# A change to a kernel

A Trainium2 kernel in Tile. Each change is traced through the code before it is run; then its result is given, and at the end why.

## The inputs

From the reference program:

~~~python
D_MODEL = 1024
BATCH = 1
SEQ = 1024
DEPTH = 2
DEC_BATCH = 8
DEC_SEQ = 1
PAST_LEN = 1024
PAGE_SIZE = 128
N_META = 16
N_A = DEPTH // 2
N_B = DEPTH - N_A
POOL_WINDOWS = (2, 4, 8, 16)
N_POOL_GROUPS = len(POOL_WINDOWS)
POOL_GC = D_MODEL // N_POOL_GROUPS
MAX_POOL = max(POOL_WINDOWS)
POOL_STATE = MAX_POOL - 1
HEAD_DIM = 64
N_HEADS = D_MODEL // HEAD_DIM
N_KV_HEADS = 4
GROUP = N_HEADS // N_KV_HEADS
KV_DIM = N_KV_HEADS * HEAD_DIM
WINDOW = 128
BLOCK = 128
ATTN_SCALE = HEAD_DIM ** -0.5
D_FF = 2816
CONV_W = 3
ALPHA = (2.0 * DEPTH) ** 0.25
BETA = (8.0 * DEPTH) ** -0.25
LN_EPS = 1e-5
NEG = -1e30
kernel_name = "yoco_pool_swa_sink_convffn_step"
_drawn_inputs = setup_inputs
def setup_inputs(seed: int = 0) -> dict:
    key = jax.random.key(seed)
    ks = jax.random.split(key, 26)
    nrm = jax.random.normal
    f32 = jnp.float32
    kv_col_scale = jnp.concatenate([jnp.ones((KV_DIM,), f32), jnp.full((KV_DIM,), BETA, f32)])
    return {
        "x_prompt": nrm(ks[0], (BATCH, SEQ, D_MODEL), f32),
        "x_sample": nrm(ks[1], (DEC_BATCH, DEC_SEQ, D_MODEL), f32),
        "state_pool": nrm(ks[2], (N_A, DEC_BATCH, POOL_STATE, D_MODEL), f32),
        "state_conv": nrm(ks[3], (DEPTH, DEC_BATCH, CONV_W - 1, D_FF), f32),
        "state_k_win": nrm(ks[4], (DEC_BATCH, WINDOW, N_KV_HEADS, HEAD_DIM), f32),
        "state_v_win": nrm(ks[5], (DEC_BATCH, WINDOW, N_KV_HEADS, HEAD_DIM), f32),
        "meta_tokens": nrm(ks[6], (N_META, D_MODEL), f32),
        "pool_w": nrm(ks[7], (N_A, N_POOL_GROUPS, POOL_GC, POOL_GC), f32) * (POOL_GC ** -0.5) * BETA,
        "pool_scale": 1.0 + 0.1 * nrm(ks[8], (N_A, D_MODEL), f32),
        "w_kv": nrm(ks[9], (D_MODEL, 2 * KV_DIM), f32) * (D_MODEL ** -0.5) * kv_col_scale,
        "b_kv": 0.02 * nrm(ks[10], (2 * KV_DIM,), f32),
        "attn_w_q": nrm(ks[11], (N_B, D_MODEL, N_HEADS * HEAD_DIM), f32) * (D_MODEL ** -0.5),
        "attn_b_q": 0.02 * nrm(ks[12], (N_B, N_HEADS * HEAD_DIM), f32),
        "attn_sinks": 0.5 * nrm(ks[13], (N_B, N_HEADS), f32),
        "attn_w_o": nrm(ks[14], (N_B, N_HEADS * HEAD_DIM, D_MODEL), f32) * ((N_HEADS * HEAD_DIM) ** -0.5) * BETA,
        "attn_b_o": 0.02 * nrm(ks[15], (N_B, D_MODEL), f32),
        "ffn_w_in": nrm(ks[16], (DEPTH, D_MODEL, 2 * D_FF), f32) * (D_MODEL ** -0.5),
        "ffn_conv_w": nrm(ks[17], (DEPTH, CONV_W, D_FF), f32) * (CONV_W ** -0.5),
        "ffn_conv_b": 0.02 * nrm(ks[18], (DEPTH, D_FF), f32),
        "ffn_w_out": nrm(ks[19], (DEPTH, D_FF, D_MODEL), f32) * (D_FF ** -0.5) * BETA,
        "ln_mix_g": 1.0 + 0.05 * nrm(ks[20], (DEPTH, D_MODEL), f32),
        "ln_mix_b": 0.02 * nrm(ks[21], (DEPTH, D_MODEL), f32),
        "ln_ffn_g": 1.0 + 0.05 * nrm(ks[22], (DEPTH, D_MODEL), f32),
        "ln_ffn_b": 0.02 * nrm(ks[23], (DEPTH, D_MODEL), f32),
    }
def setup_inputs(seed=0):
    import zlib
    import numpy as np
    out = dict(_drawn_inputs(seed))
    spreads = {}
    factors = {'meta_tokens': 4.21,
     'attn_b_q': 64.0,
     'attn_sinks': 41.341,
     'attn_b_o': 3.982,
     'ffn_conv_b': 8.0}
    for name, (base, spread) in spreads.items():
        noise = np.random.default_rng([zlib.crc32(name.encode()), seed]).standard_normal(out[name].shape)
        drawn = base * np.exp(spread * noise) if base else spread * noise
        out[name] = __import__('jax').numpy.asarray(drawn.astype(out[name].dtype))
    for name, factor in factors.items():
        out[name] = (out[name] * factor).astype(out[name].dtype)
    return out
~~~

## The kernel

This version passes the check below.

~~~python
from contextlib import ExitStack, nullcontext
import concourse.bass as bass
import concourse.tile as tile
from concourse import mybir
from concourse._compat import with_exitstack
F32 = mybir.dt.float32
F32R = mybir.dt.float32r
AF = mybir.ActivationFunctionType
ALU = mybir.AluOpType
AX = mybir.AxisListType
P = 128
D = 1024
KT = D // P
SEQ = 1024
NMETA = 16
NS = 8
DFF = 2816
NF = DFF // P
ALPHA = 2.0 ** 0.5
EPS = 1e-5
NEG = -1e30
WINDOWS = (2, 4, 8, 16)
HALO = 16
CH = (2, 3, 3)
NCH = len(CH)
BLK0 = [sum(CH[:i]) for i in range(NCH)]
WP = [n * P for n in CH]
LEAD = [NMETA + NS] + [0] * (NCH - 1)
WX = [WP[i] + LEAD[i] for i in range(NCH)]
MOFF = NMETA - 2
NV = NS + 2
C_PSC = 0
C_LN = C_PSC + 8
C_CV = C_LN + 64
C_BQ = C_CV + 2 * 4 * NF
C_BK = C_BQ + 8
C_BO = C_BK + 2
NCOL = C_BO + 8
C_XS = 0
C_IC = C_XS + 8 * NS
C_SP = C_IC + 4 * NMETA
NCOL0 = C_SP + 4 * NS * 3
def r32(ap):
    return ap.bitcast(F32)
@with_exitstack
def trunk_kernel(ctx: ExitStack, tc: tile.TileContext, ins: dict, outs: dict):
    nc = tc.nc
    pool = ctx.enter_context(tc.tile_pool(name="sb", bufs=1))
    psum = ctx.enter_context(tc.tile_pool(name="ps", bufs=1, space=bass.MemoryType.PSUM))
    def bank(name, tag="mm"):
        return psum.tile([P, 512], F32, tag=tag, bufs=6 if tag == "mm" else 2, name=name)
    def tmp(shape, name, dt=F32):
        return pool.tile(shape, dt, tag="tmp", bufs=8, name=name)
    def ltmp(shape, name, dt=F32):
        return pool.tile(shape, dt, tag="lt", bufs=5, name=name)
    def tiny(shape, name):
        return pool.tile(shape, F32, tag="tiny", bufs=6, name=name)
    def hslot(shape, name, dt=F32R):
        return pool.tile(shape, dt, tag="h", bufs=12, name=name)
    cols = pool.tile([P, NCOL], F32, name="cols")
    ident = pool.tile([P, P], F32, name="ident")
    mask = pool.tile([P, 2, 256], F32, name="mask")
    nsink = pool.tile([P, 16], F32, name="nsink")
    sinkv = pool.tile([P, 2], F32, name="sinkv")
    ones = pool.tile([P, P], F32R, name="ones")
    epsc = pool.tile([P, 1], F32, name="epsc")
    cr = pool.tile([P, NF, NCH, 2], F32, name="carry")
    gs = pool.tile([P, NF, NS], F32, name="gs")
    pre = pool.tile([P, NF, NS], F32, name="pre")
    kb0 = pool.tile([P, 2, NMETA + NS], F32, name="kb0")
    q32 = pool.tile([P, 8, NV], F32, name="q32")
    def xh_tile(c, m, name, dt=F32R):
        return pool.tile([P, WX[c]], dt, tag=f"xh{c}_{m}", name=f"{name}{c}_{m}")
    xh = [[xh_tile(c, m, "xh") for m in range(KT)] for c in range(NCH)]
    xl = [pool.tile([P, KT, WX[c]], F32R, name=f"xl{c}") for c in range(NCH)]
    def col(i):
        return cols[:, i:i + 1]
    def load_w(src, name, tag="w", pieces=1, w=None):
        raw = pool.tile([P, 1024], F32, tag="raw", bufs=2, name=f"raw_{name}")
        nc.sync.dma_start(raw, src)
        if w is None:
            w = pool.tile([P, 2, 1024], F32R, tag=tag, bufs={"w": 4, "wo": 2}.get(tag, 1), name=f"w_{name}")
        n = 1024 // pieces
        for i in range(pieces):
            s = slice(i * n, (i + 1) * n)
            nc.scalar.copy(w[:, 0, s], raw[:, s])
            nc.gpsimd.tensor_tensor(w[:, 1, s], raw[:, s], r32(w[:, 0, s]), ALU.subtract)
        return w
    halves = tc.dram_tile([4, P, 2, 1024], F32, name="halves")
    def split_ahead():
        srcs = [ins["wk"][i] for i in range(2)] + [ins["wv"][:, 1024 * i:1024 * (i + 1)] for i in range(2)]
        for i, src in enumerate(srcs):
            for a, e in ((0, 384), (384, 768), (768, 1024)):
                lo = ltmp([P, e - a], f"sl{i}_{a}", F32R)
                nc.sync.dma_start(r32(lo), src[:, a:e])
                hi = ltmp([P, e - a], f"sh{i}_{a}", F32R)
                nc.scalar.copy(hi, r32(lo))
                nc.gpsimd.tensor_tensor(lo, r32(lo), r32(hi), ALU.subtract)
                nc.sync.dma_start(halves[i][:, 0, a:e], r32(hi))
                nc.sync.dma_start(halves[i][:, 1, a:e], r32(lo))
                yield
    def load_halves(i, name):
        w = pool.tile([P, 2, 1024], F32R, tag="w", bufs=4, name=f"w_{name}")
        nc.sync.dma_start(r32(w), halves[i])
        return w
    def mm3(out, wts, movs):
        n = len(wts)
        for k in range(n):
            (wh, wl), (mh, ml) = wts[k], movs[k]
            nc.tensor.matmul(out, lhsT=wh, rhs=mh, start=(k == 0), stop=False)
            nc.tensor.matmul(out, lhsT=wh, rhs=ml, start=False, stop=False)
            nc.tensor.matmul(out, lhsT=wl, rhs=mh, start=False, stop=(k == n - 1))
    def wparts(w, nk=KT):
        return [(w[:, 0, k * P:(k + 1) * P], w[:, 1, k * P:(k + 1) * P]) for k in range(nk)]
    def xparts(c, c0, c1):
        return [(xh[c][k][:, c0:c1], xl[c][:, k, c0:c1]) for k in range(KT)]
    def colsum(parts, W, name, on_pe, own=False, split=False, pairs=False, step=KT):
        ps = bank(f"ps_{name}", "ln")[:, :W]
        if on_pe:
            n = KT // 2 if pairs else KT
            for k in range(n):
                if pairs:
                    t = hslot([P, W], f"pr{k}_{name}", F32)
                    (nc.gpsimd if k < n // 2 else nc.vector).tensor_tensor(t, parts(2 * k), parts(2 * k + 1), ALU.add)
                else:
                    t = parts(k)
                nc.tensor.matmul(ps, lhsT=r32(ones), rhs=t, start=(k == 0), stop=(k == n - 1))
            return ps
        s = [None, None]
        for m in range(0, KT, 2):
            i = m // 2 % 2
            a, b = parts(m), parts(m + 1)
            eng = nc.vector if split and i else nc.gpsimd
            if s[i] is None:
                s[i] = a if own else ltmp([P, W], f"s{i}_{name}")
                eng.tensor_tensor(s[i], a, b, ALU.add)
            else:
                eng.tensor_tensor(s[i], s[i], a, ALU.add)
                eng.tensor_tensor(s[i], s[i], b, ALU.add)
            if (m + 2) % step == 0 and m + 2 < KT:
                yield
        s, s1 = s
        nc.gpsimd.tensor_tensor(s, s, s1, ALU.add)
        sh = ltmp([P, W], f"sh_{name}", F32R)
        sl = ltmp([P, W], f"sl_{name}", F32R)
        nc.scalar.copy(sh, s)
        nc.vector.tensor_tensor(sl, s, r32(sh), ALU.subtract)
        nc.tensor.matmul(ps, lhsT=ones, rhs=sh, start=True, stop=False)
        nc.tensor.matmul(ps, lhsT=ones, rhs=sl, start=False, stop=True)
        return ps
    def exp_tables():
        tc.keep_in_program_order(nc.scalar.preload_act_table_set("natural_log_exp_and_others"))
    marks = []
    def layer_norm(*args, **kw):
        for _ in ln_steps(*args, **kw):
            pass
    def ln_steps(z, W, lni, c, xo, name, out=None, on_pe=False, on_pool=(), lnexp=False, split=False, fin=False):
        again = isinstance(z, list)
        if not again:
            zt, z = z, [z[:, m, :] for m in range(KT)]
        mu = yield from colsum(lambda m: z[m], W, "mu" + name, on_pe, split=split, pairs=fin)
        yield
        def sq(m):
            zm = z[m]
            d = nc.vector.tensor_tensor(zm, zm, mu, ALU.subtract)
            if m == KT - 1:
                marks.append(d.ins)
            t = (hslot if fin else ltmp)([P, W], f"sq_{name}_{m}", F32)
            nc.scalar.activation(t, zm, AF.Square)
            return t
        var = yield from colsum(sq, W, "var" + name, on_pe, own=True, split=split, step=2 if again else KT)
        yield
        rstd = ltmp([P, W], f"rstd_{name}")
        if lnexp:
            nc.scalar.activation(rstd, var, AF.Ln, bias=epsc)
            nc.scalar.activation(rstd, rstd, AF.Exp, scale=-0.5)
        else:
            nc.scalar.activation(rstd, var, AF.Sqrt, bias=epsc)
            nc.vector.reciprocal(rstd, rstd)
        yield
        for m in range(KT):
            g, b = col(C_LN + 16 * lni + m), col(C_LN + 16 * lni + 8 + m)
            zm = z[m]
            y = ltmp([P, W], f"y_{name}_{m}") if again else zm
            if m in on_pool:
                nc.gpsimd.tensor_tensor(y, zm, rstd, ALU.mult)
                zm = y
                if again:
                    xh[c][m] = xh_tile(c, m, "xa")
                if fin:
                    nc.gpsimd.tensor_scalar(zm, zm, g, b, ALU.mult, ALU.add)
                else:
                    nc.scalar.activation(zm, zm, AF.Identity, bias=b, scale=g)
                if out is None:
                    h, l = xh[c][m][:, xo:xo + W], xl[c][:, m, xo:xo + W]
                    nc.scalar.copy(h, zm)
                    nc.gpsimd.tensor_tensor(l, zm, r32(h), ALU.subtract)
            else:
                nc.vector.scalar_tensor_tensor(y, zm, g, rstd, ALU.mult, ALU.mult)
                zm = y
                if again:
                    xh[c][m] = xh_tile(c, m, "xa")
                if out is not None:
                    nc.scalar.activation(zm, zm, AF.Identity, bias=b)
                else:
                    h, l = xh[c][m][:, xo:xo + W], xl[c][:, m, xo:xo + W]
                    nc.scalar.activation(h, zm, AF.Identity, bias=b)
                    nc.vector.scalar_tensor_tensor(l, zm, b, r32(h), ALU.add, ALU.subtract)
            if m % 2 == 1:
                if out is not None:
                    nc.sync.dma_start(out[:, m - 1:m + 1, :], zt[:, m - 1:m + 1, :])
                yield
    def acc_tile(c, W, name):
        return pool.tile([P, KT, W], F32, tag=f"acc{c}", name=name)
    def pool_raw(c, g):
        Wr = HALO + WP[c]
        r0 = NMETA + BLK0[c] * P
        raw = pool.tile([P, 2, Wr], F32, tag="wo" if g == 3 else "raw", bufs=2, name=f"praw{c}_{g}")
        nc.sync.dma_start(raw, ins["xq"][:, 2 * g:2 * g + 2, r0:r0 + Wr])
        return raw
    W0 = HALO + NMETA + WP[0]
    raw0 = pool.tile([P, KT, W0], F32, tag="acc1", name="raw0")
    pw = [hslot([P, 2, 2, P], f"pw{g}", F32) for g in range(4)]
    cols0 = ltmp([P, NCOL0], "cols0")
    spt = tmp([P, 4, NS, 15], "spt")
    for k0, k1 in ((0, 2), (6, 8)):
        nc.sync.dma_start(raw0[:, k0:k1], ins["xq"][:, k0:k1, :W0])
        if k0 == 0:
            nc.sync.dma_start(cols0, ins["cols0"])
            nc.sync.dma_start(pw[0], ins["pw"][:, :512])
            nc.sync.dma_start(pw[1], ins["pw"][:, 512:1024])
    nc.sync.dma_start(cols, ins["cols"])
    nc.sync.dma_start(raw0[:, 2:6], ins["xq"][:, 2:6, :W0])
    nc.sync.dma_start(spt, ins["sp"])
    nc.sync.dma_start(pw[2], ins["pw"][:, 1024:1536])
    nc.sync.dma_start(pw[3], ins["pw"][:, 1536:])
    xst = cols0[:, C_XS:C_XS + 8 * NS].rearrange("p (k s) -> p k s", s=NS)
    invc = cols0[:, C_IC:C_IC + 4 * NMETA].rearrange("p (g t) -> p g t", g=4)
    spl = cols0[:, C_SP:C_SP + 12 * NS].rearrange("p (k s r) -> p k s r", s=NS, r=3)
    nc.vector.memset(r32(ones), 1.0 / D)
    nc.vector.memset(epsc, EPS)
    def pool_chunk(c):
        W = WX[c]
        z = acc_tile(c, W, f"zp{c}")
        Ws = WP[c] + (NMETA if c == 0 else 0)
        p0 = HALO + Ws - WP[c]
        if c == 0:
            dsm = ltmp([P, KT, NS], "dsm")
        raws, curs, last = {}, {}, {}
        def sums(g):
            raws[g] = raw0[:, 2 * g:2 * g + 2, :] if c == 0 else pool_raw(c, g)
            for kk in range(2):
                k = 2 * g + kk
                mk = hslot if c and g == 3 else tmp
                bufs = [mk([P, HALO + Ws], f"pt{i}_{c}_{k}", F32) for i in range(1 if g == 0 else 2)]
                cur, sh, lo, i = raws[g][:, kk, :], 1, 0, 0
                while sh < WINDOWS[g]:
                    lo += sh
                    eng = nc.gpsimd if g == 3 or sh == 4 else nc.vector
                    eng.tensor_tensor(bufs[i][:, lo:], cur[:, lo:], cur[:, lo - sh:HALO + Ws - sh], ALU.add)
                    cur, sh, i = bufs[i], sh * 2, 1 - i
                curs[k] = cur
        def rest(g):
            w, raw = WINDOWS[g], raws[g]
            dt = hslot([P, 2, W], f"pd{c}_{g}", F32)
            ks = slice(2 * g, 2 * g + 2)
            for kk in range(2):
                x, cur = raw[:, kk, :], curs[2 * g + kk]
                if c == 0:
                    nc.vector.tensor_tensor(dt[:, kk, :NMETA], cur[:, HALO:HALO + NMETA], invc[:, g, :], ALU.mult)
                    nc.vector.tensor_tensor(dt[:, kk, :NMETA], dt[:, kk, :NMETA], x[:, HALO:HALO + NMETA], ALU.subtract)
                last[g] = nc.vector.scalar_tensor_tensor(dt[:, kk, LEAD[c]:], cur[:, p0:], 1.0 / w, x[:, p0:], ALU.mult, ALU.subtract).ins
            if c == 0:
                if w == 2:
                    nc.vector.tensor_tensor(dsm[:, ks], spl[:, ks, :, 2], xst[:, ks], ALU.add)
                else:
                    st = spl[:, ks] if g == 1 else spt[:, 2 * g - 4:2 * g - 2, :, 16 - w:]
                    nc.vector.tensor_reduce(dsm[:, ks], st, AX.X, ALU.add)
                    nc.vector.tensor_tensor(dsm[:, ks], dsm[:, ks], xst[:, ks], ALU.add)
                nc.vector.scalar_tensor_tensor(dt[:, :, NMETA:NMETA + NS], dsm[:, ks], 1.0 / w, xst[:, ks], ALU.mult, ALU.subtract)
            yield
            nc.scalar.mul(z[:, ks, LEAD[c]:], raw[:, :, p0:], ALPHA)
            if c == 0:
                nc.scalar.mul(z[:, ks, :NMETA], raw[:, :, HALO:HALO + NMETA], ALPHA)
                nc.scalar.mul(z[:, ks, NMETA:NMETA + NS], xst[:, ks], ALPHA)
            for e in range(2):
                m = 2 * g + e
                ps = bank(f"pp{c}_{m}")[:, :W]
                for kk in range(2):
                    nc.tensor.matmul(ps, lhsT=pw[g][:, kk, e, :], rhs=dt[:, kk, :], start=(kk == 0), stop=(kk == 1))
                nc.vector.scalar_tensor_tensor(z[:, m, :], ps, col(C_PSC + m), z[:, m, :], ALU.mult, ALU.add)
        sums(3)
        for g in range(4):
            with tc.issue_after(last[g - 1]) if c == 0 and g else nullcontext():
                if g < 3:
                    sums(g)
                r = rest(g)
                next(r)
            next(r, 0)
        return z
    def cvc(L, j, f):
        return C_CV + (L * 4 + j) * NF + f
    def ffn_pre(L):
        st = pool.tile([P, NF, 2, NS], F32, tag="tmp", bufs=8, name=f"st{L}")
        nc.sync.dma_start(st, ins["sc"][L])
        def bc(j):
            return cols[:, cvc(L, j, 0):cvc(L, j, 0) + NF].rearrange("p (f o) -> p f o", o=1).broadcast_to([P, NF, NS])
        nc.gpsimd.tensor_tensor(pre, st[:, :, 0, :], bc(0), ALU.mult)
        nc.gpsimd.tensor_tensor(pre, pre, bc(3), ALU.add)
        nc.gpsimd.tensor_tensor(st[:, :, 1, :], st[:, :, 1, :], bc(1), ALU.mult)
        nc.gpsimd.tensor_tensor(pre, pre, st[:, :, 1, :], ALU.add)
    silu = []
    def ffn(L, first_w):
        gx0 = [0 if L == 0 or c else MOFF for c in range(NCH)]
        ux0 = [0 if L == 0 or c else NMETA for c in range(NCH)]
        lead = [WX[c] - ux0[c] - WP[c] for c in range(NCH)]
        UW = [WX[c] - ux0[c] for c in range(NCH)]
        wg, wu = first_w
        hts, wos, acc = {}, {}, {}
        def ffn1(f, c, wg, wu):
            W, WG, n = UW[c], WX[c] - gx0[c], WP[c]
            pg = bank(f"pg{L}_{f}_{c}")[:, :WG]
            mm3(pg, wparts(wg), xparts(c, gx0[c], WX[c]))
            pu = bank(f"pu{L}_{f}_{c}")[:, :W]
            mm3(pu, wparts(wu), xparts(c, ux0[c], WX[c]))
            w0, w1, w2, b = (col(cvc(L, j, f)) for j in range(4))
            ct = tmp([P, W], f"c{L}_{f}_{c}")
            if c == 0 and L == 0:
                ns = NMETA + n
                g = tmp([P, 2 + ns], f"g{L}_{f}_{c}")
                nc.gpsimd.memset(g[:, 0:2], 0.0)
                nc.scalar.copy(g[:, 2:2 + NMETA], pg[:, :NMETA])
                nc.scalar.copy(gs[:, f, :], pg[:, NMETA:NMETA + NS])
                nc.scalar.copy(g[:, 2 + NMETA:], pg[:, NMETA + NS:])
                t1 = tmp([P, ns], f"t{L}_{f}_{c}")
                nc.gpsimd.tensor_scalar(t1, g[:, 0:ns], w0, b, ALU.mult, ALU.add)
                nc.vector.scalar_tensor_tensor(t1, g[:, 1:1 + ns], w1, t1, ALU.mult, ALU.add)
                nc.vector.scalar_tensor_tensor(ct[:, :NMETA], g[:, 2:2 + NMETA], w2, t1[:, :NMETA], ALU.mult, ALU.add)
                nc.vector.scalar_tensor_tensor(ct[:, NMETA + NS:], g[:, 2 + NMETA:], w2, t1[:, NMETA:], ALU.mult, ALU.add)
            else:
                ns = n
                g = tmp([P, 2 + n], f"g{L}_{f}_{c}")
                if c == 0:
                    nc.scalar.copy(g[:, 0:2], pg[:, 0:2])
                    nc.scalar.copy(gs[:, f, :], pg[:, 2:2 + NS])
                else:
                    nc.gpsimd.tensor_copy(g[:, 0:2], cr[:, f, c - 1, :])
                nc.scalar.copy(g[:, 2:], pg[:, WG - n:])
                cc = ct[:, lead[c]:]
                nc.gpsimd.tensor_scalar(cc, g[:, 0:n], w0, b, ALU.mult, ALU.add)
                nc.vector.scalar_tensor_tensor(cc, g[:, 1:1 + n], w1, cc, ALU.mult, ALU.add)
                nc.vector.scalar_tensor_tensor(cc, g[:, 2:], w2, cc, ALU.mult, ALU.add)
            nc.gpsimd.tensor_copy(cr[:, f, c, :], g[:, ns:ns + 2])
            if c == 0:
                nc.vector.scalar_tensor_tensor(ct[:, lead[0] - NS:lead[0]], gs[:, f, :], w2, pre[:, f, :], ALU.mult, ALU.add)
            silu.append(nc.scalar.activation(ct, ct, AF.Silu).ins)
            nc.vector.tensor_tensor(ct, ct, pu, ALU.mult)
            ht = hslot([P, 2, W], f"h{L}_{f}_{c}")
            nc.scalar.copy(ht[:, 0, :], ct)
            nc.vector.tensor_tensor(ht[:, 1, :], ct, r32(ht[:, 0, :]), ALU.subtract)
            hts[f, c] = ht
        def ffn2(gi, c):
            fs = (2 * gi, 2 * gi + 1)
            W = UW[c]
            if gi == 0:
                acc[c] = acc_tile(c, W, f"acc{L}_{c}")
            for m in range(KT):
                ps = bank(f"po{L}_{gi}_{c}_{m}")[:, :W]
                wts = [(wos[f][:, 0, m * P:(m + 1) * P], wos[f][:, 1, m * P:(m + 1) * P]) for f in fs]
                mm3(ps, wts, [(hts[f, c][:, 0, :], hts[f, c][:, 1, :]) for f in fs])
                a = acc[c][:, m, :]
                if gi == 0:
                    h, l = r32(xh[c][m][:, ux0[c]:]), r32(xl[c][:, m, ux0[c]:])
                    nc.vector.scalar_tensor_tensor(a, h, ALPHA, ps, ALU.mult, ALU.add)
                    nc.vector.scalar_tensor_tensor(a, l, ALPHA, a, ALU.mult, ALU.add)
                else:
                    nc.vector.tensor_tensor(a, a, ps, ALU.add)
        def ffn2_last(gi, c):
            f0, f1 = 2 * gi, 2 * gi + 1
            W, n, done = UW[c], 4, {}
            def part(m, f, start):
                if start:
                    done[m] = bank(f"po{L}_{gi}_{c}_{m}")[:, :W]
                ms = slice(m * P, (m + 1) * P)
                ht = hts[f, c]
                for i, (s, t) in enumerate(((0, 0), (0, 1), (1, 0))):
                    nc.tensor.matmul(done[m], lhsT=wos[f][:, s, ms], rhs=ht[:, t, :], start=(start and i == 0), stop=(not start and i == 2))
            for m in range(n):
                part(m, f0, True)
            for m in range(KT):
                if m >= n:
                    part(m, f0, True)
                part(m, f1, False)
                nc.vector.tensor_tensor(acc[c][:, m, :], acc[c][:, m, :], done[m], ALU.add)
        def ffn_ln(c):
            o0 = 0 if c == 0 else NS + BLK0[c] * P
            fin = L == 1 and c == NCH - 1
            return ln_steps(acc[c], UW[c], 2 * L + 1, c, ux0[c], f"f{L}{c}", out=outs["yT"][:, :, o0:o0 + UW[c]] if L == 1 else None,
                            on_pe=fin, on_pool=(6, 7), lnexp=c >= NCH - 2, split=True, fin=fin)
        def load_wo(f, tag="wo"):
            wos[f] = load_w(ins["wout"][L, f], f"wo{L}_{f}", tag)
        def load_in(f, tag="w"):
            return load_w(ins["win"][L, f], f"g{L}_{f}", tag), load_w(ins["win"][L, NF + f], f"u{L}_{f}", tag)
        win = {0: first_w, 1: load_in(1), 2: load_in(2, "wo")}
        for c in range(NCH):
            for f in range(3):
                ffn1(f, c, *win[f])
        win[3] = load_in(3)
        load_wo(0)
        load_wo(1)
        gi = 0
        ahead = split_ahead() if L == 0 else iter(())
        for f in range(3, NF - 2):
            win[f + 1] = load_in(f + 1)
            for c in range(NCH):
                ffn1(f, c, *win[f])
                if c == 1 and f > 4:
                    with tc.issue_after(silu[-1]):
                        next(ahead, 0)
            if f == 3 or f % 2 == 0:
                for c in range(NCH):
                    ffn2(gi, c)
                gi += 1
                load_wo(2 * gi)
                load_wo(2 * gi + 1)
        win[NF - 1] = load_in(NF - 1)
        lns = []
        for c in range(NCH):
            ffn1(NF - 2, c, *win[NF - 2])
            if c == 0:
                for cc in range(NCH):
                    ffn2(gi, cc)
                load_wo(NF - 2)
                load_wo(NF - 1)
            ffn1(NF - 1, c, *win[NF - 1])
            if c == NCH - 1:
                exp_tables()
                for _ in lns[0]:
                    if L == 1:
                        break
            ffn2_last(gi + 1, c)
            lns = lns + [ffn_ln(c)]
            if c == NCH - 2:
                for _ in range(2):
                    next(lns[-1])
            else:
                if L == 1 and c == NCH - 1:
                    next(lns[1])
                    next(lns[1])
                    with tc.issue_after(marks[-1]):
                        for _ in lns[0]:
                            pass
                for _ in lns[-1]:
                    pass
                lns = []
        nc.sync.dma_start(outs["ncp"][L], cr[:, :, NCH - 1, :])
        nc.sync.dma_start(outs["ncs"][L], gs)
    first = None
    exp_tables()
    for c in range(NCH):
        z = pool_chunk(c)
        layer_norm(z, WX[c], 0, c, 0, f"m0{c}", on_pe=(c < 2), on_pool=(6, 7), lnexp=True)
        if c == 1:
            first = (load_w(ins["win"][0, 0], "g0_0"), load_w(ins["win"][0, NF], "u0_0"))
            ffn_pre(0)
    for t, n in ((ident, "ident"), (mask, "mask"), (nsink, "sinkb")):
        nc.sync.dma_start(t, ins[n])
    nc.sync.dma_start(sinkv[:80], ins["sinkv"])
    nc.gpsimd.tensor_scalar(nsink, nsink, -1.0, None, ALU.mult)
    ffn(0, first)
    nc.sync.dma_start(outs["npp"], ins["xtail"])
    nc.sync.dma_start(outs["nps"][:, :14 * D], ins["spn"][:, D:])
    nc.sync.dma_start(outs["nps"][:, 14 * D:], ins["xsn"])
    nc.sync.dma_start(outs["nco"], ins["sco"])
    nc.sync.dma_start(outs["kold"], ins["kn"][:, 256:])
    nc.sync.dma_start(outs["vold"], ins["vn"][:, 256:])
    KS = [pool.tile([P, 2, 9 * P], F32R, tag="wo", bufs=2, name=f"KS{c}") for c in range(2)]
    V0 = pool.tile([P, 1 + CH[0], 2, 256], F32R, tag="acc0", name="V0")
    V1 = pool.tile([P, 8 - CH[0], 2, 256], F32R, tag="acc2", name="V1")
    def vblk(b):
        return V0[:, b] if b <= CH[0] else V1[:, b - 1 - CH[0]]
    bvb = hslot([P, 256], "bvb", F32)
    nc.sync.dma_start(bvb, ins["bv"])
    wk = [load_halves(i, f"wk{i}") for i in range(2)]
    wv = [load_halves(2 + i, f"wv{i}") for i in range(2)]
    for i in range(2):
        nc.gpsimd.memset(r32(KS[i][:, :, :P]), 0.0)
    nc.gpsimd.memset(r32(V0[:, 0]), 0.0)
    def proj_k(c, i):
        ps = bank(f"pk{c}_{i}")[:, :WX[c]]
        mm3(ps, wparts(wk[i]), xparts(c, 0, WX[c]))
        b = col(C_BK + i)
        if c == 0:
            n0 = LEAD[0]
            nc.scalar.activation(kb0[:, i, :n0], ps[:, :n0], AF.Identity, bias=b)
        d0 = P + BLK0[c] * P
        segs = [(LEAD[c], WX[c], d0)] + ([(0, LEAD[0], 0)] if c == 0 else [])
        for a, e, o in segs:
            for hf in range(2):
                rs, os_ = slice(64 * hf, 64 * hf + 64), slice(64 - 64 * hf, 128 - 64 * hf)
                hi = KS[i][rs, hf, o:o + e - a]
                nc.scalar.activation(hi, ps[rs, a:e], AF.Identity, bias=b[rs])
                nc.vector.scalar_tensor_tensor(KS[i][os_, hf, o:o + e - a], ps[rs, a:e], b[rs], r32(hi), ALU.add, ALU.subtract)
        if c == NCH - 1:
            kt = tmp([P, P], f"kout{i}")
            nc.scalar.activation(kt, ps[:, WX[c] - P:], AF.Identity, bias=b)
            nc.sync.dma_start(outs["kp"][:, i, :], kt)
    vb0 = ltmp([P, 256], "vb0")
    def proj_v(c):
        blks = ([(0, 0, LEAD[0])] if c == 0 else []) + [(1 + BLK0[c] + j, LEAD[c] + j * P, P) for j in range(CH[c])]
        for bi, x0, M in blks:
            ps = bank(f"pv{bi}")
            n = 0
            for k in range(KT):
                w = wv[k // 4]
                ws = slice((k % 4) * 256, (k % 4 + 1) * 256)
                for xx, s in ((xh[c][k], 0), (xl[c][:, k], 0), (xh[c][k], 1)):
                    nc.tensor.matmul(ps[:M, :256], lhsT=xx[:, x0:x0 + M], rhs=w[:, s, ws], start=(n == 0), stop=(n == 3 * KT - 1))
                    n += 1
            v = vb0 if bi == 0 else tmp([P, 256], f"v{bi}")
            vt = vblk(bi)
            nc.vector.tensor_tensor(v[:M], ps[:M, :256], bvb[:M], ALU.add)
            nc.scalar.copy(vt[:M, 0, :], v[:M])
            nc.vector.tensor_tensor(vt[:M, 1, :], v[:M], r32(vt[:M, 0, :]), ALU.subtract)
            if bi == 8:
                nc.sync.dma_start(outs["vp"], v)
            yield
    O = {}
    class Q:
        def __init__(self, c, t, w):
            self.c, self.t, self.x0 = c, t, (MOFF if c == 0 else 0)
            self.W, self.n, self.done = WX[c] - self.x0, WP[c], 0
            self.ps = bank(f"pq{c}_{t}")[:, :self.W]
            self.q1 = hslot([P, 2, self.n], f"q1_{c}_{t}")
            self.q2 = hslot([P, 2, self.n], f"q2_{c}_{t}")
            self.w = w
        def slice(self, upto):
            mv = xparts(self.c, self.x0, WX[self.c])
            wt = wparts(self.w)
            for n in range(self.done, upto):
                k, i = divmod(n, 3)
                nc.tensor.matmul(self.ps, lhsT=wt[k][i // 2], rhs=mv[k][i % 2], start=(n == 0), stop=(n == 3 * KT - 1))
            self.done = upto
            if upto == 3 * KT:
                self.finish()
        def finish(self):
            ps, t = self.ps, self.t
            b = col(C_BQ + t)
            if self.c == 0:
                nc.scalar.activation(q32[:, t, :], ps[:, :NV], AF.Identity, bias=b)
            pq = ps[:, self.W - self.n:]
            for i in range(2):
                rs, os_ = slice(64 * i, 64 * i + 64), slice(64 - 64 * i, 128 - 64 * i)
                hi = self.q1[rs, i, :]
                nc.scalar.activation(hi, pq[rs], AF.Identity, bias=b[rs])
                nc.sync.dma_start(r32(self.q2[os_, i, :]), r32(hi))
            for i in range(2):
                rs, os_ = slice(64 * i, 64 * i + 64), slice(64 - 64 * i, 128 - 64 * i)
                hi, lo = self.q1[rs, i, :], self.q2[rs, i, :]
                nc.vector.scalar_tensor_tensor(lo, pq[rs], b[rs], r32(hi), ALU.add, ALU.subtract)
                nc.sync.dma_start(r32(self.q1[os_, i, :]), r32(lo))
    def att_s(u, q):
        c, t, j = u
        ps = bank(f"s{c}_{t}_{j}")
        e = tmp([P, 2, 257], f"e{c}_{t}_{j}")
        mx = tiny([P, 2, 2], f"mx{c}_{t}_{j}")
        kb = BLK0[c] + j
        for i in range(2):
            o = ps[:, 256 * i:256 * i + 256]
            kk = KS[t // 4][:, i, kb * P:kb * P + 256]
            nc.tensor.matmul(o, lhsT=q.q1[:, i, j * P:(j + 1) * P], rhs=kk, start=True, stop=False)
            nc.tensor.matmul(o, lhsT=q.q2[:, i, j * P:(j + 1) * P], rhs=kk, start=False, stop=True)
        ns = nsink[:, 2 * t:2 * t + 2]
        nc.gpsimd.tensor_copy(e[:, :, 256], ns)
        for i in range(2):
            nc.vector.tensor_tensor_reduce(e[:, i, :256], ps[:, 256 * i:256 * i + 256], mask[:, 0 if kb == 0 else 1, :], -0.125,
                                           ns[:, i:i + 1], ALU.add, ALU.min, mx[:, 0, i:i + 1])
            nc.scalar.activation(e[:, i, :], e[:, i, :], AF.Exp, bias=mx[:, 0, i:i + 1], scale=-1.0, accum_out=mx[:, 1, i:i + 1])
        nc.vector.reciprocal(mx[:, 1, :], mx[:, 1, :])
        for i in range(2):
            nc.vector.tensor_scalar(e[:, i, :256], e[:, i, :256], mx[:, 1, i:i + 1], None, ALU.mult)
        return e
    def att_t(u, e):
        c, t, j = u
        tp = bank(f"tp{c}_{t}_{j}")
        for k in range(2):
            for i in range(2):
                nc.tensor.transpose(out=tp[:, k * 256 + i * P:k * 256 + (i + 1) * P], in_=e[:, i, k * P:(k + 1) * P], identity=ident)
        ph, pl = (ring[:, k, :] for k in next(slots))
        nc.scalar.copy(ph, tp)
        nc.vector.tensor_tensor(pl, tp, r32(ph), ALU.subtract)
        return ph, pl
    def att_v(u, ph, pl):
        c, t, j = u
        kb = BLK0[c] + j
        vs = slice((t // 4) * P, (t // 4 + 1) * P)
        if j == 0:
            O[c, t] = hslot([P, 2, WP[c] + (NV if c == 0 else 0)], f"o{c}_{t}")
        o = O[c, t]
        av = bank(f"av{c}_{t}_{j}")[:, :256]
        n = 0
        for k in range(2):
            V = vblk(kb + k)
            for s, p_ in ((0, ph), (0, pl), (1, ph)):
                nc.tensor.matmul(av, lhsT=V[:, s, vs], rhs=p_[:, k * 256:(k + 1) * 256], start=(n == 0), stop=(n == 5))
                n += 1
        a = (NV if c == 0 else 0) + j * P
        parts = [(slice(64 * i, 64 * i + 64), av[64 * i:64 * i + 64, i * P:(i + 1) * P]) for i in range(2)]
        for rs, src in parts:
            nc.scalar.copy(o[rs, 0, a:a + P], src)
        for rs, src in parts:
            nc.vector.tensor_tensor(o[rs, 1, a:a + P], src, r32(o[rs, 0, a:a + P]), ALU.subtract)
    def load_state(i):
        kv = pool.tile([P, 2, NS, P], F32, tag="w", bufs=4, name=f"kv{i}")
        nc.sync.dma_start(kv[:, 0], ins["kst"][i])
        nc.sync.dma_start(kv[:, 1], ins["vst"][i])
        nc.gpsimd.tensor_copy(kv[:, 0, :, 0], kb0[:, i, NMETA:NMETA + NS])
        nc.sync.dma_start(kv[0:1, 1, :, :], vb0[NMETA:NMETA + NS, i * P:(i + 1) * P])
        return kv
    def att_virtual(i, kv):
        NR = NV * 8
        kst, vst = kv[:, 0], kv[:, 1]
        qb = tmp([P, NV, 8], f"qb{i}")
        nc.gpsimd.memset(qb, 0.0)
        for hf in range(2):
            rs = slice(64 * hf, 64 * hf + 64)
            nc.vector.tensor_copy(qb[rs, :, 4 * hf:4 * hf + 4], q32[rs, 4 * i:4 * i + 4, :].rearrange("p g v -> p v g"))
        yield
        ps = bank(f"vs{i}")
        vmask = tmp([P, P], f"vmask{i}")
        nc.sync.dma_start(vmask[:NR], ins["vmask"])
        nc.tensor.matmul(ps[:NMETA, :16], lhsT=kb0[:, i, :NMETA], rhs=qb[:, :2, :], start=True, stop=True)
        for v in range(2, NV):
            nc.tensor.matmul(ps[:, v * 8:v * 8 + 8], lhsT=kst[:, v - 2, :], rhs=qb[:, v, :], start=True, stop=True)
        st = tmp([P, NR], f"vst{i}")
        nc.gpsimd.memset(st[:, :16], 0.0)
        nc.vector.tensor_copy(st[:NMETA, :16], ps[:NMETA, :16])
        nc.vector.tensor_copy(st[:, 16:], ps[:, 16:NR])
        yield
        tp = bank(f"vt{i}")
        nc.tensor.transpose(out=tp[:NR, :P], in_=st, identity=ident)
        e = tmp([P, P], f"ve{i}")
        mx = tiny([P, 4], f"vm{i}")
        sk = sinkv[:NR, i:i + 1]
        nc.vector.tensor_tensor_reduce(e[:NR], tp[:NR, :P], vmask[:NR], 0.125, sk, ALU.add, ALU.max, mx[:NR, 0:1])
        nc.gpsimd.tensor_scalar(mx[:NR, 1:2], mx[:NR, 0:1], -1.0, None, ALU.mult)
        nc.scalar.activation(e[:NR], e[:NR], AF.Exp, bias=mx[:NR, 1:2], accum_out=mx[:NR, 2:3])
        nc.scalar.activation(mx[:NR, 3:4], sk, AF.Exp, bias=mx[:NR, 1:2])
        nc.gpsimd.tensor_tensor(mx[:NR, 2:3], mx[:NR, 2:3], mx[:NR, 3:4], ALU.add)
        nc.vector.reciprocal(mx[:NR, 2:3], mx[:NR, 2:3])
        nc.vector.tensor_scalar(e[:NR], e[:NR], mx[:NR, 2:3], None, ALU.mult)
        yield
        tp2 = bank(f"vt2{i}")
        nc.tensor.transpose(out=tp2[:, :NR], in_=e[:NR], identity=ident[:NR, :NR])
        pt = tmp([P, NR], f"vp{i}")
        nc.vector.tensor_copy(pt, tp2[:, :NR])
        yield
        av = bank(f"vav{i}")
        nc.tensor.matmul(av[:, :16], lhsT=vb0[:NMETA, i * P:(i + 1) * P], rhs=pt[:NMETA, :16], start=True, stop=True)
        for v in range(2, NV):
            nc.tensor.matmul(av[:, v * 8:v * 8 + 8], lhsT=vst[:, v - 2, :], rhs=pt[:, v * 8:v * 8 + 8], start=True, stop=True)
        avr = av[:, :NR].rearrange("p (v g) -> p v g", g=8)
        for g in range(4):
            for hf in range(2):
                rs = slice(64 * hf, 64 * hf + 64)
                o = O[0, 4 * i + g]
                nc.scalar.copy(o[rs, 0, :NV], avr[rs, :, 4 * hf + g])
                nc.vector.tensor_tensor(o[rs, 1, :NV], avr[rs, :, 4 * hf + g], r32(o[rs, 0, :NV]), ALU.subtract)
    def o_weights(c, half, mp):
        return load_w(ins["wo"][half, mp], f"wo_{c}_{half}_{mp}", pieces=2)
    def o_piece(c, half, m, w, z):
        x0 = MOFF if c == 0 else 0
        W = WX[c] - x0
        ps = bank(f"pz{c}_{half}_{m}", "ln")[:, :W]
        o = (m % 2) * 512
        wts = [(w[:, 0, o + k * P:o + (k + 1) * P], w[:, 1, o + k * P:o + (k + 1) * P]) for k in range(4)]
        mm3(ps, wts, [(O[c, 4 * half + t][:, 0, :], O[c, 4 * half + t][:, 1, :]) for t in range(4)])
        if half == 0:
            y = tmp([P, W], f"zx{c}_{m}")
            nc.scalar.activation(y, r32(xh[c][m][:, x0:]), AF.Identity, bias=col(C_BO + m), scale=ALPHA)
            nc.vector.scalar_tensor_tensor(y, r32(xl[c][:, m, x0:]), ALPHA, y, ALU.mult, ALU.add)
            z.append(xh_tile(c, m, "z", F32)[:, :W])
            nc.vector.tensor_tensor(z[m], y, ps, ALU.add)
        else:
            nc.vector.tensor_tensor(z[m], z[m], ps, ALU.add)
    def later_kv():
        vals = (None for c in range(1, NCH) for _ in proj_v(c))
        next(vals)
        yield
        for i in range(2):
            proj_k(2, i)
            yield
        for _ in vals:
            yield
    for i in range(2):
        proj_k(0, i)
    for _ in proj_v(0):
        pass
    for i in range(2):
        proj_k(1, i)
    heads = [(c, t) for c in range(NCH) for t in range(8)]
    ring = pool.tile([P, 6, 512], F32R, tag="acc1", name="ring")
    slots = iter([(k, k + 1) for _ in range(64) for k in (4, 0, 2)])
    early = ring[:, :4, :].rearrange("p (a b) c -> p a (b c)", a=2)
    wq = {0: load_w(ins["wq"][0], "wq0", pieces=2, w=early)}
    qs = {heads[0]: Q(0, 0, wq[0])}
    qs[heads[0]].slice(24)
    fill = later_kv()
    next(fill)
    nc.sync.dma_start(outs["knew"], kb0[:, :, NMETA:NMETA + NS])
    nc.sync.dma_start(outs["vnew"], vb0[NMETA:NMETA + NS, :])
    exp_tables()
    LAG_T, LAG_V = 3, 5
    units = [(c, t, j) for c, t in heads for j in range(CH[c])]
    es, pts, side, jobs = {}, {}, [], []
    for c in range(NCH):
        base = units.index((c, 0, 0))
        for half, at in ((0, base + 6 * CH[c] + 3), (1, base + 8 * CH[c] + LAG_V)):
            jobs += [(at + m, c, half, m) for m in range(KT)]
    wo, za, lns = {}, {}, []
    def want_wo(i):
        if i < len(jobs) and jobs[i][1:] not in wo:
            _, c, half, m = jobs[i]
            w = o_weights(c, half, m // 2)
            wo[c, half, m], wo[c, half, m + 1] = w, w
    def run_job(i):
        _, c, half, m = jobs[i]
        if (half, m) == (0, 0):
            za[c] = []
        o_piece(c, half, m, wo[c, half, m], za[c])
        if (half, m) == (1, KT - 1):
            lns.append(ln_steps(za[c], WX[c] - (MOFF if c == 0 else 0), 2, c, MOFF if c == 0 else 0, f"m1{c}", lnexp=True, on_pool=(1, 3, 5, 7)))
    ji = 0
    for n in range(len(units) + LAG_V + 1):
        if n < len(units):
            c, t, j = units[n]
            h = heads.index((c, t))
            if h + 1 < len(heads):
                nc_, nt_ = heads[h + 1]
                if j == 0:
                    wq[h + 1] = load_w(ins["wq"][nt_], f"wq{h + 1}", pieces=2, w=early if h == 0 else None)
                    qs[nc_, nt_] = Q(nc_, nt_, wq[h + 1])
                if c == 0 and j == 0 and t in (3, 5):
                    kv = load_state(t // 4)
                qs[nc_, nt_].slice(24 * (j + 1) // CH[c])
            if c == 0 and j == 0 and t in (3, 7):
                side.append((n, att_virtual(t // 4, kv)))
            es[n] = att_s(units[n], qs[c, t])
        if 0 <= n - LAG_T < len(units):
            pts[n - LAG_T] = att_t(units[n - LAG_T], es.pop(n - LAG_T))
        if 0 <= n - LAG_V < len(units):
            att_v(units[n - LAG_V], *pts.pop(n - LAG_V))
        next(fill, 0)
        if n % 3 == 0:
            for g in lns:
                next(g, 0)
        for n0, g in list(side):
            if (n - n0 < 3 or n - n0 >= LAG_V + 1) and next(g, 0) == 0:
                side.remove((n0, g))
        if ji < len(jobs) and n >= jobs[ji][0] - 3:
            want_wo(ji)
        if ji < len(jobs) and n >= jobs[ji][0]:
            want_wo(ji + 1)
            want_wo(ji + 2)
            run_job(ji)
            ji += 1
    first = None
    while ji < len(jobs):
        want_wo(ji)
        want_wo(ji + 2)
        if ji == len(jobs) - 4:
            first = (load_w(ins["win"][1, 0], "g1_0"), load_w(ins["win"][1, NF], "u1_0"))
        run_job(ji)
        ji += 1
    for g in lns:
        for _ in g:
            pass
    ffn_pre(1)
    ffn(1, first)
_OUTS = {
    "yT": (P, KT, NS + SEQ), "npp": (15, D), "nps": (NS, 15 * D), "ncp": (2, P, NF, 2), "ncs": (2, P, NF, NS),
    "nco": (2 * NS, DFF), "kold": (NS, 127 * 256), "vold": (NS, 127 * 256), "kp": (P, 2, P), "vp": (P, 256),
    "knew": (P, 2, NS), "vnew": (NS, 256),
}
def _lay_out(inputs):
    import numpy as np
    a = {k: np.asarray(v) for k, v in inputs.items()}
    f = np.float32
    o = {}
    def fm(x):
        return x.T.reshape(-1, P, x.shape[0]).transpose(1, 0, 2)
    xp, xs, meta = a["x_prompt"][0], a["x_sample"][:, 0], a["meta_tokens"]
    o["xq"] = fm(np.concatenate([np.zeros((HALO, D), f), meta, xp], 0))
    sp = a["state_pool"][0]
    spf = sp.reshape(NS, 15, KT, P).transpose(3, 2, 0, 1)
    o["sp"] = spf[:, 4:]
    o["spn"] = sp.reshape(NS, 15 * D)
    o["xsn"] = xs
    o["xtail"] = xp[-15:]
    o["sc"] = a["state_conv"].reshape(2, NS, 2, NF, P).transpose(0, 4, 3, 2, 1)
    o["sco"] = a["state_conv"][:, :, 1].reshape(2 * NS, DFF)
    o["kst"] = a["state_k_win"].transpose(2, 3, 0, 1).reshape(2, P, NS, P)
    o["vst"] = a["state_v_win"].reshape(NS, P, 2, P).transpose(2, 1, 0, 3)
    o["kn"] = a["state_k_win"].reshape(NS, P * 256)
    o["vn"] = a["state_v_win"].reshape(NS, P * 256)
    o["pw"] = a["pool_w"][0].reshape(4, 2, P, 256).transpose(2, 0, 1, 3).reshape(P, 2048)
    wkv = a["w_kv"]
    o["wk"] = wkv[:, :256].reshape(KT, P, 2, P).transpose(2, 1, 0, 3).reshape(2, P, 1024)
    o["wv"] = wkv[:, 256:].reshape(KT, P, 256).transpose(1, 0, 2).reshape(P, 2048)
    wq = a["attn_w_q"][0].reshape(KT, P, 2, 2, 4, 64)
    o["wq"] = wq.transpose(2, 4, 1, 0, 3, 5).reshape(8, P, 1024)
    wo = a["attn_w_o"][0].reshape(2, 2, 4, 64, KT, P)
    wo = wo.transpose(0, 4, 1, 3, 2, 5).reshape(2, 4, 2, P, 4, P)
    o["wo"] = wo.transpose(0, 1, 3, 2, 4, 5).reshape(2, 4, P, 1024)
    o["win"] = a["ffn_w_in"].reshape(2, KT, P, 2 * NF, P).transpose(0, 3, 2, 1, 4).reshape(2, 2 * NF, P, 1024)
    o["wout"] = a["ffn_w_out"].reshape(2, NF, P, 1024)
    bq = a["attn_b_q"][0].reshape(2, 2, 4, 64).transpose(1, 3, 0, 2).reshape(P, 8)
    def pc(v):
        return v.reshape(-1, P).T
    parts = [pc(a["pool_scale"][0])]
    for L in range(2):
        parts += [pc(a["ln_mix_g"][L]), pc(a["ln_mix_b"][L]), pc(a["ln_ffn_g"][L]), pc(a["ln_ffn_b"][L])]
    for L in range(2):
        parts += [pc(a["ffn_conv_w"][L, j]) for j in range(3)] + [pc(a["ffn_conv_b"][L])]
    parts += [bq, pc(a["b_kv"][:256]), pc(a["attn_b_o"][0])]
    o["cols"] = np.concatenate(parts, 1)
    o["bv"] = np.broadcast_to(a["b_kv"][256:], (P, 256))
    sk = a["attn_sinks"][0].reshape(2, 2, 4)
    o["sinkb"] = np.broadcast_to(sk.transpose(0, 2, 1).reshape(16), (P, 16))
    o["sinkv"] = np.broadcast_to(sk.reshape(2, 8).T[None], (NV, 8, 2)).reshape(NV * 8, 2)
    i, j = np.arange(P)[:, None], np.arange(P)[None, :]
    cur = j <= i
    first = (j < NMETA) & (j - NMETA > i - P)
    m = np.stack([np.concatenate([first, cur], 1), np.concatenate([j > i, cur], 1)], 1)
    o["mask"] = np.where(m, f(0), f(NEG))
    vm = np.ones((NV, 8, P), bool)
    vm[0] = np.arange(P) < NMETA - 1
    vm[1] = np.arange(P) < NMETA
    o["vmask"] = np.where(vm.reshape(NV * 8, P), f(0), f(NEG))
    t = np.arange(NMETA) + 1
    invc = np.broadcast_to(np.stack([f(1) / np.minimum(w, t).astype(f) for w in WINDOWS]).reshape(1, -1), (P, 4 * NMETA))
    o["cols0"] = np.concatenate([fm(xs).reshape(P, -1), invc, spf[:, :4, :, 12:].reshape(P, -1)], 1)
    o["ident"] = np.eye(P, dtype=f)
    return {k: np.ascontiguousarray(v) for k, v in o.items()}
def kernel(**inputs):
    import numpy as np
    import concourse.bacc as _bacc
    from concourse.bass_utils import run_bass_kernel_spmd as _run
    nc = _bacc.Bacc("TRN2", target_bir_lowering=False, num_devices=1, dynamic_dma_scratch_size=1024)
    arrays = _lay_out(inputs)
    ins = {k: nc.dram_tensor(f"in_{k}", v.shape, F32, kind="ExternalInput").ap() for k, v in arrays.items()}
    outs = {k: nc.dram_tensor(f"out_{k}", s, F32, kind="ExternalOutput").ap() for k, s in _OUTS.items()}
    with tile.TileContext(nc, schedule_with_timeline_sim=True) as tc:
        trunk_kernel(tc, ins, outs)
    res = _run(nc, [{f"in_{k}": v for k, v in arrays.items()}], core_ids=[0]).results[0]
    r = {k: res[f"out_{k}"] for k in _OUTS}
    y = r["yT"].transpose(2, 1, 0).reshape(NS + SEQ, D)
    ncp = r["ncp"].transpose(0, 3, 2, 1).reshape(2, 1, 2, DFF)
    ncn = r["ncs"].transpose(0, 3, 2, 1).reshape(2, NS, 1, DFF)
    nco = r["nco"].reshape(2, NS, 1, DFF)
    kp = r["kp"].transpose(2, 1, 0).reshape(1, P, 4, 64)
    vp = r["vp"].reshape(1, P, 4, 64)
    knew = r["knew"].transpose(2, 1, 0).reshape(NS, 1, 4, 64)
    vnew = r["vnew"].reshape(NS, 1, 4, 64)
    return (
        np.ascontiguousarray(y[NS:].reshape(1, SEQ, D)), np.ascontiguousarray(y[:NS].reshape(NS, 1, D)),
        r["npp"].reshape(1, 1, 15, D), r["nps"].reshape(1, NS, 15, D),
        np.ascontiguousarray(ncp), np.concatenate([nco, ncn], 2),
        np.ascontiguousarray(kp), vp,
        np.concatenate([r["kold"].reshape(NS, 127, 4, 64), knew], 1),
        np.concatenate([r["vold"].reshape(NS, 127, 4, 64), vnew], 1),
    )
~~~

## The check

Each version is built for the chip and then run in the instruction-level simulator with its race detector on. The run must end, and the outputs must be finite and agree with the reference within bounds. A version can fail by a data race, a semaphore race, a deadlock, NaN or inf, wrong values, a read of memory that it has not written, or a refusal by the build. The simulator fills memory that was never written with NaN and refuses most reads of bytes that still belong to an earlier tile. Tile gives a tile its slot at its first write; tiles of one tag take their slots in the order in which the code first writes them, while other ready work may be reordered; a deadlock over slots is found when the kernel is built.

## Change 1, to the kernel above

~~~diff
--- before.py
+++ after.py
@@ -396,7 +396,7 @@
             o0 = 0 if c == 0 else NS + BLK0[c] * P
             fin = L == 1 and c == NCH - 1
             return ln_steps(acc[c], UW[c], 2 * L + 1, c, ux0[c], f"f{L}{c}", out=outs["yT"][:, :, o0:o0 + UW[c]] if L == 1 else None,
-                            on_pe=fin, on_pool=(6, 7), lnexp=c >= NCH - 2, split=True, fin=fin)
+                            on_pe=fin, on_pool=() if fin else (6, 7), lnexp=c >= NCH - 2, split=True, fin=fin)
         def load_wo(f, tag="wo"):
             wos[f] = load_w(ins["wout"][L, f], f"wo{L}_{f}", tag)
         def load_in(f, tag="w"):
@@ -684,13 +684,12 @@
         else:
             nc.vector.tensor_tensor(z[m], z[m], ps, ALU.add)
     def later_kv():
-        vals = (None for c in range(1, NCH) for _ in proj_v(c))
-        next(vals)
-        yield
+        for _ in proj_v(1):
+            yield
         for i in range(2):
             proj_k(2, i)
             yield
-        for _ in vals:
+        for _ in proj_v(2):
             yield
     for i in range(2):
         proj_k(0, i)
@@ -715,8 +714,8 @@
     es, pts, side, jobs = {}, {}, [], []
     for c in range(NCH):
         base = units.index((c, 0, 0))
-        for half, at in ((0, base + 6 * CH[c] + 3), (1, base + 8 * CH[c] + LAG_V)):
-            jobs += [(at + m, c, half, m) for m in range(KT)]
+        jobs += [(base + 6 * CH[c] + 2 + m, c, 0, m) for m in range(KT)]
+        jobs += [(base + 8 * CH[c] + LAG_V + 3 * m // 2, c, 1, m) for m in range(KT)]
     wo, za, lns = {}, {}, []
     def want_wo(i):
         if i < len(jobs) and jobs[i][1:] not in wo:
~~~

### Trace

1. The diff, hunk by hunk.
 - Hunk 1: `on_pool=() if fin else (6, 7)`. For L=1, c=2 it moves m=6,7 of the final norm to the other branch. It touches the `acc2` tile, `rstd` and the output DMA.
 - Hunk 2: `later_kv` now runs all of `proj_v(1)`, then `proj_k(2, 0)` and `proj_k(2, 1)`, then `proj_v(2)`. It touches `KS`, `V1`, the mm banks (6) and the lifetimes of `wk`, `wv` in tag "w" (4 slots).
 - Hunk 3: job times. Half 0 moves from +3 to +2; half 1 uses `3 * m // 2` in place of `m`. It touches the "w" tag (wo weights), `O`, `za` and the "ln" banks.

2. Hunk 1. With `fin`, `out` is given, `again` is false because `acc[c]` is a tile, and so y is zm. For m=6,7 the line is `nc.vector.scalar_tensor_tensor(y, zm, g, rstd, ALU.mult, ALU.mult)`, then `nc.scalar.activation(zm, zm, AF.Identity, bias=b)`. All operands are SBUF fp32; g and b are [P,1] columns; `rstd` is written earlier in the same generator. The result is zm·g·rstd + b, the same value as before. At m=7 the DMA `out[:, m - 1:m + 1, :]` follows both writes. This hunk closes.

3. Hunk 2, the sequence by hand. `proj_v(1)` has blocks 1+2+j = 3, 4, 5, each followed by a yield.
 - Before: pre-loop block 3; n=0 `proj_k(2,0)`; n=1 `proj_k(2,1)`; n=2 block 4; n=3 block 5; n=4,5,6 blocks 6, 7, 8.
 - After: pre-loop block 3; n=0 block 4; n=1 block 5; n=2 `proj_k(2,0)`; n=3 `proj_k(2,1)`; n=4,5,6 blocks 6, 7, 8.
 Inside a trip, `next(fill, 0)` comes after the `load_w`, the Q slice, `att_s`, `att_t` and `att_v`.

4. Are the values still there in time? Chunk 2's keys are first read by `att_s` at unit 40 (16 units of chunk 0, 24 of chunk 1). V blocks 3 to 5 are first needed by chunk 1's `att_v` at n=21 or later. Both are written by n=6, and `xh`, `xl` are replaced only from the later norms on. The data order closes.

5. Do the lifetimes of the "w" slots still fit? Tag "w" has `bufs={"w": 4, ...}`, and `load_halves` uses `tag="w", bufs=4`. The four most recent tiles before the loop are wk0, wk1, wv0, wv1, which fill all four slots. Their last readers:
 - wk0: `proj_k(2, 0)`, now in trip n=2;
 - wk1: `proj_k(2, 1)`, now in trip n=3;
 - wv0 and wv1: block 8, in trip n=6, since each block reads `wv[k // 4]` for k=0..7.

6. Which tile asks for a "w" slot next? `wq[0]` is `w=early`, in `ring`. At n=0 (h=0), `wq[1]` also gets `early`, so no "w" slot. At n=1, j=1 and no load is made. At n=2 (c=0, t=1, j=0, h=1), `wq[2] = load_w(ins["wq"][2], ..., w=None)` takes a "w" tile. Its first write is `nc.scalar.copy(w[:, 0, s], raw[:, s])`. It needs one of the four slots to have been released.
 Before the change wk0 was released after n=0 and wk1 after n=1, so `wq[2]` found a slot. Now, at that point in the code, none of the four has had its last reader: wk0's comes later in the same trip.

7. Could reordering save it, with the `proj_k(2,0)` matmuls scheduled ahead of the wq2 copy? Engines may take other ready work early, so the question is whether `proj_k(2,0)` is ready without wq2. It writes `bank("pk2_0")`, tag "mm". Earlier in trip n=2 the code makes `Q(0, 2, wq[2])` with `bank("pq0_2")`, also "mm", and `qs[nc_, nt_].slice(24 * (j + 1) // CH[c])` is slice(12): matmuls with `lhsT=wt[k][i // 2]` from wq2 are the first write of `pq0_2`. Tiles of one tag are first written in code order, so `pk2_0` cannot take its bank until `pq0_2` has been first written.
 The cycle is:
 - the copy into wq2 waits for a "w" slot;
 - the earliest possible release is wk0 or wk1, after `proj_k(2,0)` or `proj_k(2,1)`; wv0 and wv1 wait for block 8, later still;
 - all of those first write "mm" banks that come after `pq0_2` in code order;
 - `pq0_2`'s first write reads wq2.
 No choice of schedule breaks it, because `pq0_2` cannot be written without the weights. The number of mm banks does not matter.

8. Does an older "w" tile leave a spare slot? Tiles of the tag before wk0 belong to `ffn(0, first)`; they occupy slots that wk and wv take over, as only four exist. All four of wk0, wk1, wv0, wv1 must be resident before `proj_k(0, i)`, `proj_v(0)` and `proj_k(1, i)` run, and they stay referenced afterwards. There is no fifth slot.

9. Hunk 3, briefly. Chunk 0: half 0 due at 14..21, half 1 at 21, 22, 24, 25, 27, 28, 30, 31; one job runs per trip, so half 1 begins at 22. Half 0 reads O[0,0..3]: `att_v` of unit 7 runs at n=12, and `att_virtual(0)`, started at n=6, steps at 6, 7, 8, 12, 13 and ends at 13, before 14. Half 1: unit 15's `att_v` is at n=20, and `att_virtual(1)` steps at 14, 15, 16, 20, 21, before 22. Chunk 1: half 0 due at 36..43, its t=3 units done by 16+11+5=32; half 1 due from 45, with unit 39 finished at 44. Chunk 2: half 0 from 60, half 1 at 69..79; jobs left over run in `while ji < len(jobs)`. The order of reads holds.

10. The "w" slots for the earlier wo load: first wo tile at n=11. Alive then would be kv0 (until 13), wq6 (until 11) and kv1 (from 10), so the wo tile is the fourth. At n=12 wq7 takes wq6's slot; at n=14 wq8 takes wq7's and the next wo tile takes kv0's. This fits on its own.

11. Weighing. Hunk 1 keeps the values, and hunk 3 keeps every read behind its write. Hunk 2 makes the wq2 slot depend on `proj_k(2,0)`, which lies behind wq2's own matmuls in "mm" first-write order. The cycle exists on every schedule and is met while slots are assigned, at build. The forecast is a deadlock over the "w" slots.

Verdict before the run: it deadlocks (chance of passing: 4 in 100).

### Result

The version deadlocked.

~~~text
DeadlockException: Deadlock detected!
Tile w_wq2_8176 (needed by I-8177, InstTensorCopy from kernel.py::86) is waiting for a slot of tag 'w' of pool 'sb' (bufs=4); all of that tag's slots are held by w_wk0_7745, w_wk1_7747, w_wv0_7749, w_wv1_7751.
Tile raw_wq4_8475 (needed by I-8476, InstDMACopy from kernel.py::80) is waiting for a slot of tag 'raw' of pool 'sb' (bufs=2); all of that tag's slots are held by raw_wq2_8174, raw_wq3_8318.
If the tiles on a line above must be live at the same time, raise bufs= for their tag or give some of them another tag.
  line 852, in kernel: with tile.TileContext(nc, schedule_with_timeline_sim=True) as tc:
~~~

## Trying a fix

Step 7 found this: w_wq2_8176 is the waiting copy, and w_wk0_7745 to w_wv1_7751 are the four holders of 'w' (bufs=4). The 'raw' line follows from it. Advancing `fill` three times before the loop keeps the new order and frees wk0 and wk1 by trips 0 and 1.

~~~diff
--- before.py
+++ after.py
@@ -706,5 +706,6 @@
     qs[heads[0]].slice(24)
     fill = later_kv()
-    next(fill)
+    for _ in range(3):
+        next(fill)
     nc.sync.dma_start(outs["knew"], kb0[:, :, NMETA:NMETA + NS])
     nc.sync.dma_start(outs["vnew"], vb0[NMETA:NMETA + NS, :])
~~~

Blocks 3 to 5 precede the loop, so `proj_k(2, 0)` and `proj_k(2, 1)` return to trips 0 and 1, ahead of wq2 and wq3. Block 8 ends in trip 4. `V1` is first written earlier, but its `acc2` predecessor is released by code already emitted. The later job spacing fills tag "h" to exactly 12 at trips 30 and 54, which fits. A miscounted slot there is the remaining risk; passing is likely. Chance of passing: 90 in 100.

The patched version passed the check.

The run confirms a cure for the check; the patched version was not run on a chip. The new order is kept, but blocks 4 and 5 no longer interleave with trips 0 and 1. "exactly 12 at trips 30 and 54" is false for live "h" tiles: each peaks at 11, because `att_s` last reads the older `q1`, `q2` before `att_v` writes the new `O`. Trip 21 reaches 12. "`V1` is first written earlier" is false too: its first write is block 3, which the first `next(fill)` makes at the same place with and without the patch; only blocks 4 and 5 move ahead of the loop. And w_wq2_8176 is the waiting tile; the copy that needs it is I-8177.

## Why change 1 failed

The deciding rule is in the check's text: tiles of one tag are first written in the order in which the code writes them. The message does not print the "mm" edge of step 7; it follows from that rule. Before the change, the single `next(vals)` ahead of the `proj_k` calls protected these lines, because it let wk0 have its last reader in trip n=0, ahead of wq2.

On a chip. The build stops while the instructions are being ordered, so no program exists and nothing reaches a chip.

The trace in hindsight. The forecast was right. Steps 5 to 7 decided it.

Step 8 is false in "must be resident before `proj_k(0, i)`": `proj_k` reads only `wk[i]`, so wv0 and wv1 are first needed by `proj_v(0)`. The finding stands, because all four are held at n=2.

Step 4 is false in "replaced only from the later norms on" for `xh`: `o_piece` of half 0 already puts its `z` tiles in the `xh` slots with `z.append(xh_tile(c, m, "z", F32)[:, :W])`, in the jobs due at 36 to 43 for chunk 1 and from 60 for chunk 2. Its finding stands, because the fill is done with `xh` by n=6.

Step 2's "the same value as before" holds only up to rounding: the old branch multiplied by `rstd` first and then by `g`, the new one multiplies by `g` first. Its finding stands, because the check asks for agreement within bounds.

The patched version keeps the `on_pool` and job-time changes and passed, so the findings of steps 2, 9 and 10 hold in the simulator beside the mended fill; no run tested either hunk alone.

To carry over. When work in an interleaved generator is reordered, find where in the code each held tile has its last reader, and compare that with where a new tile of the same tag is first written; the two can lie in one trip. If all slots of the tag are held, and every such reader is written later and must first write a tile that follows, in its own tag, one whose first write needs the new tile, the slots form a cycle.
